# A change to a kernel

A Trainium2 kernel in Tile. Each change is traced through the code before it is run; then its result is given, and at the end why.

## The inputs

From the reference program:

~~~python
D_MODEL = 1024
BATCH = 1
SEQ = 512
DEPTH = 1
EPS = 1e-6
A_HEAD_DIM = 64
A_HEADS_PER_GROUP = 4
A_GROUPS = ((128, 1), (512, 4), (2048, 16))
A_HEADS = A_HEADS_PER_GROUP * len(A_GROUPS)
A_WIDTH = A_HEADS * A_HEAD_DIM
A_OUT = A_HEADS_PER_GROUP * A_HEAD_DIM
A_ROT_DIM = A_HEAD_DIM // 4
A_ROPE_THETA = 500000.0
B_HEADS = 8
B_NOPE = 64
B_ROPE = 32
B_QK = B_NOPE + B_ROPE
B_V = 64
B_Q_RANK = 512
B_KV_RANK = 256
B_ROPE_THETA = 10000.0
B_BLOCK = 128
B_OUT = B_HEADS * B_V
D_FF = 4 * D_MODEL
IN_A = 3 * A_WIDTH
IN_B = B_Q_RANK + B_KV_RANK + B_ROPE
IN_G = 2 * D_MODEL
IN_TOTAL = IN_A + IN_B + IN_G
CHUNK = 64
Q_BLOCK = 128
NEG_BIG = -1e30
EXP_CLIP = 60.0
D_MIX = D_MODEL
N_MIXERS = 4
GROUP_W = D_MIX // N_MIXERS
S5_CH = 16
S5_GROUPS = GROUP_W // S5_CH
S5_STATE = 64
S5_DT_MIN = 1e-3
S5_DT_MAX = 1e-1
HG_HEADS = 4
HG_DH = GROUP_W // HG_HEADS
FOX_HEADS = 4
FOX_DH = GROUP_W // FOX_HEADS
ML_HEADS = 4
ML_DH = GROUP_W // ML_HEADS
ML_CONV = 4
F32 = jnp.float32
def setup_inputs(seed=0):
    out = dict(first_inputs(seed))
    for name, value in second_inputs(seed + 1).items():
        if name != "x":
            out[name + "_2"] = value
    return out
def setup_inputs(seed=0):
    import zlib
    import numpy as np
    out = dict(_drawn_inputs(seed))
    spreads = {}
    factors = {'b_gate': 7.981,
     's5_lambda_re_2': 64.0,
     's5_c_re_2': 2.726,
     'mix_gain_2': 5.301,
     'ln_mix_pre_2': 3.481,
     'ln_mix_post_2': 4.694,
     'ln_ffn_pre_2': 4.369,
     'ln_ffn_post_2': 22.994,
     's5_b_re_2': 2.791,
     's5_b_im_2': 2.947,
     's5_c_im_2': 5.696}
    for name, (base, spread) in spreads.items():
        noise = np.random.default_rng([zlib.crc32(name.encode()), seed]).standard_normal(out[name].shape)
        drawn = base * np.exp(spread * noise) if base else spread * noise
        out[name] = jnp.asarray(drawn.astype(out[name].dtype))
    for name, factor in factors.items():
        out[name] = (out[name] * factor).astype(out[name].dtype)
    return out
~~~

## The kernel

This version passes the check below. Parts that the changes do not touch are left out, as marked.

~~~python
import math
from contextlib import ExitStack, contextmanager
import numpy as np
import concourse.bass as bass
import concourse.tile as tile
from concourse import mybir
from concourse._compat import with_exitstack
F32 = mybir.dt.float32
F32R = mybir.dt.float32r
BF16 = mybir.dt.bfloat16
U32 = mybir.dt.uint32
I32 = mybir.dt.int32
# ... lines 13 to 179 left out
def program(ctx: ExitStack, tc: tile.TileContext, A, out):
# ... lines 181 to 188 left out
    gpool = ctx.enter_context(tc.tile_pool(name="glob", bufs=1))
    psum = ctx.enter_context(tc.tile_pool(name="ps", bufs=1, space=bass.MemoryType.PSUM))
# ... lines 191 to 204 left out
    def acc():
        return psum.tile([128, 512], F32, name="acc", tag="acc", bufs=4)
    def mps():
        return psum.tile([128, 512], F32, name="mps", tag="mps", bufs=2)
    def ops():
        return psum.tile([128, 512], F32, name="ops", tag="ops", bufs=2)
# ... lines 211 to 225 left out
        tiles = []
# ... lines 227 to 230 left out
            tiles.append((new("wraw", F32, WB[0]), new("whi", F32R, WB[1]), new("wlo", F32R, WB[1]),
                          UOFF[key], n, len(r)))
# ... lines 233 to 254 left out
        PE.matmul(ps, lhsT=w[0], rhs=x[0], start=first, stop=False)
        PE.matmul(ps, lhsT=w[0], rhs=x[1], start=False, stop=False)
        PE.matmul(ps, lhsT=w[1], rhs=x[0], start=False, stop=last)
# ... lines 258 to 270 left out
    def lin(ps, w, xs, ts=ALL, ks=None):
# ... lines 272 to 274 left out
    def lin_fm(xs, keys, eng=DVE):
        ps = acc()
# ... lines 277 to 299 left out
    def layer(ms, keys, xs, sink, first=0, carry=None, last=0, post=None, nxt=None, ahead=(), late=None):
# ... lines 301 to 303 left out
        if head:
            before, pre = carry
            A, B = head[:len(head) // 2], head[len(head) // 2:]
            half = lambda i: (ops if i in spare else acc)()[:, 0:256]
# ... lines 308 to 349 left out
        if tail:
            ws = {m: wtile(keys(m)) for m in tail}
            pss = {m: acc() for m in tail}
# ... lines 353 to 455 left out
        ps = mps()
# ... lines 457 to 464 left out
        def sink(self, m, ps, ts, part=None):
# ... lines 466 to 488 left out
                h = gpool.tile([128, 4, 256], F32, name="hr", tag="hr", bufs=2)
# ... lines 490 to 549 left out
    def mix1(new):
# ... lines 551 to 568 left out
        zp = [acc() for _ in range(NZ)]
# ... lines 570 to 610 left out
        for m in range(8):
# ... lines 612 to 615 left out
            pa, pb = acc(), acc()
# ... lines 617 to 627 left out
    def mixers1(xs, zs, r_tm, rho, RX, rp, maskb, shpick):
        fill = Fill(2)
# ... lines 630 to 632 left out
        def proj_v(g):
# ... lines 634 to 636 left out
            for j in range(5 if g == 0 else 4):
                ps = acc()
# ... lines 639 to 656 left out
        def proj_qk(g, nm):
# ... lines 658 to 660 left out
            for j in range(4):
                ps = acc()
# ... lines 663 to 692 left out
        def proj_qr():
            us = ktiles([wunit("uqr")], 0, 256)
            for j in range(4):
                ps = acc()
# ... lines 697 to 712 left out
        def proj_vb():
            us = ktiles([wunit("uv")], 0, 512)
            for j in range(4):
                ps = acc()
# ... lines 717 to 719 left out
        def proj_pair(p):
            w = wtile([("uq", p)])
            ps = acc()
# ... lines 723 to 730 left out
            ps = acc()
# ... lines 732 to 740 left out
        class ItemA:
# ... lines 742 to 755 left out
            def scores(self):
# ... lines 757 to 759 left out
                S, self.P = acc(), u("P")
# ... lines 761 to 794 left out
            def out(self):
                g, jp, e = self.g, self.j0 // 2, self.e
                if (g, jp) not in pos:
                    pos[g, jp] = ops()
# ... lines 799 to 835 left out
        def combine_a():
            for a in range(2):
                ps = acc()
# ... lines 839 to 845 left out
        class ItemB:
            def __init__(self, p, i, e):
                self.p, self.i, self.e = p, i, e
            def scores(self):
# ... lines 850 to 852 left out
                S = acc()
# ... lines 854 to 866 left out
            def out(self):
                p, i, e = self.p, self.i, self.e
                if i == 0 and e == 0:
                    pos["b", p] = ops()
# ... lines 871 to 875 left out
                if i == 3 and e == 1:
# ... lines 877 to 880 left out
                    ends.append(lambda: self.end(o))
            def end(self, o):
                tp = mps()
                for i in range(4):
                    PE.transpose(tp[:, 128 * i:128 * i + 128], o[:, 128 * i:128 * i + 128], ident)
                OB.append(split(tp, nm="ob", tag="h"))
# ... lines 887 to 889 left out
        def gate(m, tag):
            w, ps = wtile([("G", m)]), acc()
# ... lines 892 to 904 left out
        for g in range(3):
            fill.plan.extend([proj_v(g), proj_qk(g, "q"), proj_qk(g, "k")])
        fill.plan.extend([mixed([proj_qr(), proj_vb()], (0, 0, 1, 0, 1, 0, 1, 1)), proj_pair(0)] + [gate(m, "g") for m in order[0:2]])
        fill(15)
# ... lines 909 to 917 left out
        for n in range(len(items) + 4):
            if n < len(items):
                if n >= 16 and (n - 16) % 8 == 0:
                    p = (n - 16) // 8
                    if p < 3:
                        fill.plan.append(proj_pair(p + 1))
                    else:
                        fill.plan.extend(gate(m, "z") for m in order[2:14])
                items[n].scores()
                fill(fills[n] if n < 16 else 1 if n % 8 in (1, 3) or n >= 40 and n % 2 else 0)
# ... lines 928 to 941 left out
        fill(2)
        for f in ends:
            f()
        fill.plan.extend(gate(m, "g") for m in order[14:16])
        while fill.plan:
            fill()
        return gates, OA, OB
    def groups(sizes, tiles, xs, sink, carry, down, hid, post, nxt, between=()):
# ... lines 950 to 1157 left out
    def mix2(carry, old, new, s5):
# ... lines 1159 to 1186 left out
        layer(list(range(8)), lambda m: [("out2", m)], Y, po.sink, ahead=ahead, late=lambda: NC.end(1),
              last=TAIL, post=po, nxt=nxt)
        return po, nxt
    def mixers2(xs, rt, rh, RX, first, s5, p2, pc, wglu, causal, hm, one256):
        def fm(nm, m, sink, eng=DVE):
            w, ps = wtile([(nm, m)], eng), acc()
            lin(ps, w, xs, ks=range(0, 4))
            yield
            lin(ps, w, xs, ks=range(4, 8))
            sink(m, ps)
            yield
        def tm(nm, sink, n=256, eng=DVE):
            us = wrows(nm, n, eng)
            for j in range(4):
                ps = acc()
                lin_tm(ps[:, 0:n], xs, tokpick(0, j), us, 0, n)
                sink(j, ps)
                yield
        fill = Fill()
        plan = fill.plan
        def traced(engine, since):
            ins = nc.cur_bb.bb.instructions
            k = next(k for k in reversed(range(len(ins))) if ins[k] is since)
            return [i for i in ins[k + 1:] if i.engine == engine and i.opcode == "Activation"]
        def last(engine):
            return next(i for i in reversed(nc.cur_bb.bb.instructions) if i.engine == engine)
        def two(nm, tag="u"):
            ts = [u(nm, tag=tag), u(nm, tag=tag)]
            return ts, [ts[j // 2][:, 256 * (j % 2):256 * (j % 2) + 256] for j in range(4)]
        f4 = lambda a: a.rearrange("p (b c) -> p b c", b=4)
        hsl = lambda h: slice(64 * h, 64 * h + 64)
        ACTE = mybir.EngineType.Activation
        mark = last(ACTE)
        UB = []
        for mt in range(2):
            UB.append(u("ub", tag="h"))
            for b in range(4):
                for i in range(4):
                    (ACT.copy if i % 2 else DVE.tensor_copy)(f4(UB[mt])[32 * i:32 * i + 32, b, :],
                                                             first["s5u", mt][32 * b:32 * b + 32, i:T:4])
        def s5_in(hb):
            v = []
            for c in range(2):
                ps = ops()
                for b in range(4):
                    PE.matmul(ps[:, 128 * b:128 * b + 128], lhsT=s5.VM[c][hb][:, 128 * b:128 * b + 128],
                              rhs=UB[hb][:, 128 * b:128 * b + 128], start=True, stop=True)
                v.append(ps)
            C, S = s5.CT[0][hb], s5.CT[1][hb]
            t = [u("s5w", tag="h") for _ in range(4)]
            DVE.tensor_tensor(t[0], v[0], C, op=OP.mult)
            DVE.tensor_tensor(t[1], v[1], S, op=OP.mult)
            DVE.tensor_tensor(t[2], v[1], C, op=OP.mult)
            DVE.tensor_tensor(t[3], v[0], S, op=OP.mult)
            POOL.tensor_tensor(t[0], t[0], t[1], op=OP.add)
            POOL.tensor_tensor(t[2], t[2], t[3], op=OP.subtract)
            DVE.tensor_tensor_scan(t[1], s5.RH[hb], t[0], 0.0, op0=OP.mult, op1=OP.add)
            DVE.tensor_tensor_scan(t[3], s5.RH[hb], t[2], 0.0, op0=OP.mult, op1=OP.add)
            DVE.tensor_tensor(t[0], t[1], C, op=OP.mult)
            DVE.tensor_tensor(t[2], t[3], S, op=OP.mult)
            DVE.tensor_tensor(t[1], t[1], S, op=OP.mult)
            DVE.tensor_tensor(t[3], t[3], C, op=OP.mult)
            X = [u("s5x") for _ in range(2)]
            for x in X:
                POOL.memset(f4(x)[:, :, 0:1], 0.0)
            POOL.tensor_tensor(f4(X[0])[:, :, 1:128], f4(t[0])[:, :, 0:127], f4(t[2])[:, :, 0:127], op=OP.subtract)
            POOL.tensor_tensor(f4(X[1])[:, :, 1:128], f4(t[1])[:, :, 0:127], f4(t[3])[:, :, 0:127], op=OP.add)
            return X
        gf = []
        def s5_out(hb, X):
            ps = ops()
            for b in range(4):
                c_ = slice(128 * b, 128 * b + 128)
                PE.matmul(ps[:, c_], lhsT=s5.TM[hb][:, c_], rhs=UB[hb][:, c_], start=True, stop=False)
                PE.matmul(ps[:, c_], lhsT=s5.CP[0][hb][:, c_], rhs=X[0][:, c_], start=False, stop=False)
                PE.matmul(ps[:, c_], lhsT=s5.CP[1][hb][:, c_], rhs=X[1][:, c_], start=False, stop=True)
            gf.append(u("gf"))
            for b in range(4):
                for i in range(4):
                    ACT.activation(gf[hb][32 * b:32 * b + 32, i:T:4],
                                   ps[32 * i:32 * i + 32, 128 * b:128 * b + 128], AF.Gelu_apprx_tanh)
        ya, ssa = [], SumSq()
        def s5_glu():
            wg = wglu.rearrange("p (k n) -> p k n", k=2)
            for m in range(2):
                ps = ops()
                for k in range(2):
                    PE.matmul(ps, lhsT=wg[:, k, 128 * m:128 * m + 128], rhs=gf[k], start=(k == 0), stop=(k == 1))
                y = u("ya")
                ACT.activation(y, ps, AF.Tanh, scale=0.5)
                DVE.scalar_tensor_tensor(y, y, 1.0, gf[m], op0=OP.add, op1=OP.mult)
                ssa.add(y)
                ya.append(y)
        def s5_norm():
            r = small(4, "r5", 1)
            rsq(r, ssa.sums(), 4 * 256)
            return r
        def s5_end(r):
            RA = spread(r)
            hg_ = CTX.cp.tile([128, 2], F32, name="hgain")
            DVE.tensor_scalar(hg_, pvc("mix_gain_2", 0, 2), 0.5, None, op0=OP.mult)
            YA = []
            for m in range(2):
                DVE.tensor_tensor(ya[m], ya[m], RA, op=OP.mult)
                YA.append(split(ya[m], hg_[:, m:m + 1], tag="g", nm="ya"))
            return YA
        def lower_bounds():
            lbt = CTX.cp.tile([128, 6], F32, name="lbt")
            lg = pvc("hgrn_lb_logits_2", 0, 2)
            DVE.tensor_tensor(lbt[:, 0:2], lg, lg, op=OP.subtract)
            ACT.activation(lbt[:, 0:2], lbt[:, 0:2], AF.Exp)
            DVE.reciprocal(lbt[:, 2:4], lbt[:, 0:2])
            DVE.tensor_tensor(lbt[:, 0:2], lbt[:, 0:2], lbt[:, 2:4], op=OP.mult)
            DVE.tensor_tensor(lbt[:, 2:4], lbt[:, 0:2], lbt[:, 0:2], op=OP.subtract)
            DVE.tensor_scalar(lbt[:, 2:4], lbt[:, 2:4], 0.0, None, op0=OP.max)
            DVE.tensor_scalar(lbt[:, 4:6], lbt[:, 2:4], -1.0, 1.0, op0=OP.mult, op1=OP.add)
            return lbt[:, 2:4], lbt[:, 4:6]
        hk, hf, b64, EX = [None] * 2, [None] * 2, [None] * 2, {}
        hq = [first["hq", m] for m in range(2)]
        def decay(m):
            z = first["hf", m]
            l1, w = u("hl1"), u("hw")
            ACT.activation(l1, z, AF.Abs)
            ACT.activation(l1, l1, AF.Exp, scale=-1.0)
            ACT.activation(l1, l1, AF.Ln, bias=1.0)
            DVE.tensor_scalar(w, z, -1.0, 60.0, op0=OP.mult, op1=OP.min)
            ACT.activation(w, w, AF.Exp)
            ACT.activation(w, w, AF.Ln, scale=lb[:, m:m + 1], bias=1.0)
            POOL.tensor_tensor(w, w, l1, op=OP.subtract)
            DVE.scalar_tensor_tensor(w, z, 0.0, w, op0=OP.min, op1=OP.add)
            DVE.scalar_tensor_tensor(l1, z, 0.0, l1, op0=OP.max, op1=OP.add)
            ACT.activation(l1, l1, AF.Exp, scale=-1.0)
            DVE.tensor_scalar(l1, l1, olb[:, m:m + 1], None, op0=OP.mult)
            hk[m] = l1
            hf[m] = w
        def hscan(m, seg):
            b = u("hb")
            for t0 in range(0, T, seg):
                DVE.tensor_tensor_scan(b[:, t0:t0 + seg], one256[:, 0:seg], hf[m][:, t0:t0 + seg], 0.0,
                                       op0=OP.mult, op1=OP.add)
            return b
        def coarse(m):
            b64[m] = hscan(m, 64)
            for L in (256, 128, 64):
                n = T // (2 * L)
                v4 = lambda a: a.rearrange("p (n s l) -> p n s l", n=n, s=2)
                b = b64[m] if L == 64 else hscan(m, L)
                E = u("hE", tag="h") if L == 64 else b
                b4, e4 = v4(b), v4(E)
                end = CTX.sp.tile([128, 4], F32, name="end", tag="end", bufs=3)[:, 0:n]
                DVE.tensor_copy(end, b4[:, :, 0, L - 1])
                POOL.tensor_tensor(e4[:, :, 0], b4[:, :, 0], end[:, :, None].to_broadcast([128, n, L]),
                                   op=OP.subtract)
                ACT.activation(e4[:, :, 0], e4[:, :, 0], AF.Exp, scale=-1.0)
                ACT.activation(e4[:, :, 1], b4[:, :, 1], AF.Exp)
                EX[L, m] = E
                DVE.tensor_tensor(e4[:, :, 0], e4[:, :, 0], v4(hk[m])[:, :, 0], op=OP.mult)
                DVE.tensor_tensor(e4[:, :, 1], e4[:, :, 1], v4(hq[m])[:, :, 1], op=OP.mult)
        G = CTX.cp.tile([128, 4, 12], F32, name="G")
        _, HV = two("hv", "g")
        def hi_sink(j, ps):
            ACT.activation(HV[j], ps[:, 0:256], AF.Copy, scale=rt[:, j:j + 1])
            DVE.scalar_tensor_tensor(G[:, j, :], ps[:, 256:268], rt[:, j:j + 1], pc("gb"), op0=OP.mult, op1=OP.add)
        LS2 = CTX.cp.tile([128, 4, 12], F32, name="LS2")
        CB = CTX.cp.tile([128, 4, 8], F32, name="CB")
        EM = CTX.cp.tile([128, 4, 4], F32, name="EM")
        def gates_log():
            LS = CTX.cp.tile([128, 4, 12], F32, name="LS")
            ACT.activation(LS, G, AF.Abs)
# ... lines 1356 to 1449 left out
        def s256_scores():
            ts = {}
            for e in range(2):
                rr = slice(64 * e, 64 * e + 64)
                for s in range(2):
                    ps = acc()
# ... lines 1456 to 1468 left out
        def s128_scores():
            ts = []
            for e in range(2):
                rr = slice(64 * e, 64 * e + 64)
                ps = acc()
# ... lines 1474 to 1481 left out
        def s128_out(ts):
            for e in range(2):
                for m in range(2):
                    h = 2 * m + e
                    for j in (1, 3):
                        PE.matmul(reg(j, h), lhsT=ts[e][:, 256 * m + 128 * (j // 2):256 * m + 128 * (j // 2) + 128],
                                  rhs=HV[j - 1][:, hsl(h)], start=start(j), stop=False)
        M2 = []
        def s64_scores():
            for e in range(2):
                rr = slice(64 * e, 64 * e + 64)
                ps = acc()
                for m in range(2):
                    for j in range(4):
                        PE.matmul(ps[0:64, 256 * m + 64 * j:256 * m + 64 * j + 64],
                                  lhsT=EX[64, m][rr, 128 * j:128 * j + 64],
                                  rhs=EX[64, m][rr, 128 * j + 64:128 * j + 128], start=True, stop=True)
                M2.append(u("s64"))
                ACT.copy(M2[e][0:64], ps[0:64])
# ... lines 1501 to 1503 left out
        def diag_mm(ops_, mask):
            for e in range(2):
                rr = slice(64 * e, 64 * e + 64)
                ps = acc()
# ... lines 1508 to 1536 left out
        class Headnorm:
# ... lines 1538 to 1555 left out
            def end(self, i):
                tp = mps()
                for a in range(2):
                    for j in range(2):
                        PE.transpose(tp[:, 256 * a + 128 * j:256 * a + 128 * j + 128],
                                     self.O[i][:, 256 * j + 128 * a:256 * j + 128 * a + 128], ident)
                for a in range(2):
                    g = pvc("mix_gain_2", self.gi + a)
                    hi, lo = (x[:, HALF[i]] for x in self.res[a])
                    src = tp[:, 256 * a:256 * a + 256]
                    ACT.activation(hi, src, AF.Copy, scale=g)
                    DVE.scalar_tensor_tensor(lo, src, g, hi.bitcast(F32), op0=OP.mult, op1=OP.subtract)
# ... lines 1568 to 1573 left out
        def d_scores(h, ncm, blocks, ST):
            m, e = h // 2, h % 2
            rr = slice(64 * e, 64 * e + 64)
            for i in blocks:
                t0, n = 128 * i, T - 128 * i
                ps = acc()
# ... lines 1580 to 1587 left out
                POOL.affine_select(out=E[:, 0:128], in_=E[:, 0:128], pattern=[[1, 128]], compare_op=OP.is_ge,
                                   fill=0.0, base=0, channel_multiplier=-1)
# ... lines 1590 to 1596 left out
        def d_end(m, po, MO):
            for jb in range(2):
                pv_ = po[jb][:, 0:260].rearrange("p (j h d) -> p j h d", j=2, h=2)
                dn = small(4, "dn", 3)
                dnv = dn.rearrange("p (j h) -> p j h", j=2)
                ACT.activation(dnv[:, :, :, None], pv_[:, :, :, 64:65], AF.Abs)
                DVE.tensor_tensor(dnv, dnv, EM[:, 2 * jb:2 * jb + 2, 2 * m:2 * m + 2], op=OP.max)
                DVE.reciprocal(dn, dn)
                DVE.tensor_tensor(MO[jb].rearrange("p (j h d) -> p j h d", j=2, h=4)[:, :, 2 * m:2 * m + 2, :],
                                  pv_[:, :, :, 0:64], dnv[:, :, :, None].to_broadcast([128, 2, 2, 64]), op=OP.mult)
        def c_scores(i, h, P, fl):
            n = 128 * i + 128
            if h == 0:
                fl[i] = small(4, "fl", 3)
            S = acc()
            PE.matmul(S[:, 0:n], lhsT=fqk["fq", h][0:97, 128 * i:n], rhs=fqk["fk", h][0:97, 0:n],
                      start=True, stop=False)
            PE.matmul(S[:, 128 * i:n], lhsT=identb, rhs=causal, start=False, stop=True)
            mx = small(1, "mxf", 6)
            DVE.tensor_reduce(mx, S[:, 0:n], axis=AX.X, op=OP.max, negate=True)
            P[i, h] = u("P", tag="h")
            ACT.activation(P[i, h][:, 0:n], S[:, 0:n], AF.Exp, bias=mx, accum_out=fl[i][:, h:h + 1])
        def c_turn(i, h, P, PT):
            n = 128 * i + 128
            tp = mps()
            for kt in range(i + 1):
                PE.transpose(tp[:, 128 * kt:128 * kt + 128], P[i, h][:, 128 * kt:128 * kt + 128], ident)
            PT[i, h] = u("PT", tag="g")
            (ACT.copy if h % 2 else DVE.tensor_copy)(PT[i, h][:, 0:n], tp[:, 0:n])
        def c_out(i, h, PT, po):
            if h == 0:
                po[i] = ops()
            for kt in range(i + 1):
                PE.matmul(po[i][:, 64 * h:64 * h + 64], lhsT=PT[i, h][:, 128 * kt:128 * kt + 128],
                          rhs=FV[kt][:, 64 * h:64 * h + 64], start=(kt == 0), stop=(kt == i))
        def c_end(i, po, fl, FOj):
            DVE.reciprocal(fl[i], fl[i])
            DVE.tensor_tensor(FOj[i].rearrange("p (h d) -> p h d", h=4),
                              po[i][:, 0:256].rearrange("p (h d) -> p h d", h=4),
                              fl[i][:, :, None].to_broadcast([128, 4, 64]), op=OP.mult)
        plan.extend([tm("hi", hi_sink, 268, POOL), tm("mv", mv_sink, 256, POOL), tm("fv", fv_sink, 256, POOL)])
        plan.append(tm("hg", hg_sink))
        plan.extend([fm("mq", m, conv(0, mq)) for m in range(2)] + [fm("mk", m, conv(1, mk)) for m in range(2)])
        plan.extend([fm("fq", m, fox_sink("fq")) for m in range(2)] + [fm("fk", m, fox_sink("fk")) for m in range(2)])
        plan.append(tm("mo", mo_sink))
        fill(2)
        X0 = s5_in(0)
        with tc.issue_after(mark):
            sets = nc.scalar.preload_act_table_set("natural_log_exp_and_others")
        with tc.issue_after(sets.ins):
            lb, olb = lower_bounds()
            for m in range(2):
                decay(m)
            fill(2)
            gates_log()
            X1 = s5_in(1)
            for m in range(2):
                coarse(m)
        logs = traced(ACTE, sets.ins)
        def logged(f):
            with ExitStack() as st:
                for i in logs:
                    st.enter_context(tc.issue_after(i))
                f()
        fill(4)
        FC = gates_1()
        fill(2)
        logged(lambda: s5_out(0, X0))
        fill(1)
        Frow = gates_2(FC)
        fill(1)
        cm = gates_2b()
        fill(1)
        logged(lambda: s5_out(1, X1))
        gates_3(cm)
        fill(4)
        po = [ops(), ops()]
        reg = lambda j, h: po[j // 2][:, 256 * (j % 2) + 64 * h:256 * (j % 2) + 64 * h + 64]
        s = s256_scores()
        fill(1)
# ... lines 1677 to 1687 stand in the diff
        diag_mm([(hk[m], hq[m]) for m in range(2)], 0)
        for li, L in enumerate((1, 2, 4, 8, 16, 32)):
            fill(1 if li < 4 else 0)
            diag_mm(level(L), li + 1)
            if li == 0:
                YA = s5_end(r)
        for e in range(2):
            DVE.tensor_copy(M2[e][64:128], SSd[e][64:128])
        fill(1)
        HO, _ = two("ho", "h")
        for i in range(2):
            for j in (2 * i, 2 * i + 1):
                for h in range(4):
                    m, e = h // 2, h % 2
                    cd = slice(256 * m + 64 * j, 256 * m + 64 * j + 64)
                    o, end = reg(j, h), j % 2 == 1 and h == 3
                    PE.matmul(o[0:64], lhsT=SSd[e][0:64, cd], rhs=HV[j][0:64, hsl(h)], start=False, stop=end)
                    PE.matmul(o[64:128], lhsT=M2[e][:, cd], rhs=HV[j][:, hsl(h)], start=False, stop=end)
            (ACT.copy if i else DVE.tensor_copy)(HO[i], po[i])
        NB = Headnorm(HO, lambda o, i: DVE.tensor_tensor(o, o, SGt[i], op=OP.mult), rh, 2, "yb")
        fill(1)
        MO, _ = two("mo")
        ST, dpo = {}, {}
        half = CTX.cp.tile([128, 4], F32, name="half")
        POOL.memset(half, 0.5)
        ncm = d_rows(0)
        fill(1)
        for n in range(5):
            if n < 4:
                d_scores(n, ncm, (0, 1), ST)
                fill(1)
                d_scores(n, ncm, (2, 3), ST)
                if n < 3:
                    ncm = d_rows(n + 1)
            if n in (0, 1):
                NB.part(n)
                fill(1)
            if n:
                if n % 2:
                    dpo = [ops(), ops()]
                d_out(n - 1, ST, dpo)
                if n % 2 == 0:
                    d_end(n // 2 - 1, dpo, MO)
            if n in (2, 3):
                NB.end(n - 2)
        while len(plan) > 1:
            fill(1)
        ND = Headnorm(MO, lambda o, i: DVE.scalar_tensor_tensor(o, SOt[i], 1.0, o, op0=OP.add, op1=OP.mult),
                      half, 6, "yd")
        FO, FOj = two("fo", "h")
        NC = Headnorm(FO, None, None, 4, "yc")
        Y = YA + NB.res + ND.res + NC.res
        ahead = []
        def out_ahead(m):
            w, ps = wtile([("out2", m)]), acc()
            ahead.append((ps, w))
            for ks in ((0, 1, 2), (3, 4, 5)):
                lin(ps, w, Y, ks=ks)
                yield
        items = [(i, h) for i in (0, 1, 3, 2) for h in range(4)]
        P, PT, cpo, cfl = {}, {}, {}, {}
        for n in range(len(items) + 4):
            if n < len(items):
                c_scores(*items[n], P, cfl)
            elif n == len(items):
                plan.extend(out_ahead(m) for m in range(4))
            fill(1 if n < 4 or n >= len(items) else 0)
            if 3 <= n < len(items) + 3:
                c_turn(*items[n - 3], P, PT)
# ... lines 1757 to 1770 stand in the diff
                        NC.end(0)
        while plan:
            fill(1)
        return Y, NC, ahead
    def ffn2(carry, old, new):
        pre = carry[1]
        pre.rows()
        R = pre.R
        hid, sil = {}, {}
        def sink(key, ps, ts):
            nm, m = key
            if nm == "gate":
                if m not in sil:
                    sil[m] = u("sil")
                a = sil[m][:, ts]
                DVE.tensor_tensor(a, ps, R[:, ts], op=OP.mult)
                ACT.activation(a, a, AF.Silu)
                return
            if m not in hid:
                hid[m] = u("hidh", F32R, tag="g"), u("hidl", F32R, tag="g")
            hi, lo = (t[:, ts] for t in hid[m])
            a = sil[m][:, ts]
            DVE.tensor_tensor(a, a, ps, op=OP.mult)
            ACT.copy(hi, a)
            DVE.tensor_tensor(lo, a, hi.bitcast(F32), op=OP.subtract)
        po = Post("ln_ffn_post_2", old, new, pre.r)
        groups(FF2, lambda m: [("gate", m), ("up", m)], pre.xs, sink, carry, lambda m, g: ("down", m, g), hid, po, None)
        po.spread(HALF[1])
        po.apply(HALF[1], None)
    hd = [dram.tile([128, KD, T], F32, name=f"hd{i}") for i in range(3)]
    with phase("m1", u=9, z=12):
        carry = mix1(hd[0])
    s5 = S5()
    with phase("f1", u=3, hid=14, s5=6):
        carry = ffn1(carry, hd[0], hd[1], [s5.scalars, lambda: s5.maps(0), lambda: s5.maps(1), s5.tables])
    with phase("m2", u=19):
        carry = mix2(carry, hd[1], hd[2], s5)
    with phase("f2", u=6):
        ffn2(carry, hd[2], out)
def kernel(**inputs):
    import concourse.bacc as bacc
    from concourse.bass_utils import run_bass_kernel_spmd
    arrays = pack(inputs)
    nc = bacc.Bacc("TRN2", target_bir_lowering=False, num_devices=1)
    aps = {n: nc.dram_tensor(f"in_{n}_dram", a.shape, mybir.dt.from_np(a.dtype), kind="ExternalInput").ap()
           for n, a in arrays.items()}
    o = nc.dram_tensor("out_0_dram", (128, KD, T), F32, kind="ExternalOutput").ap()
    with tile.TileContext(nc, schedule_with_timeline_sim=True) as tc:
        program(tc, aps, o)
    r = run_bass_kernel_spmd(nc, [{f"in_{n}_dram": a for n, a in arrays.items()}], core_ids=[0])
    got = r.results[0]["out_0_dram"]
    return np.ascontiguousarray(got.transpose(2, 1, 0).reshape(1, T, D))
~~~

## The check

Each version is built for the chip and then run in the instruction-level simulator with its race detector on. The run must end, and the outputs must be finite and agree with the reference within bounds. A version can fail by a data race, a semaphore race, a deadlock, NaN or inf, wrong values, a read of memory that it has not written, or a refusal by the build. The simulator fills memory that was never written with NaN and refuses most reads of bytes that still belong to an earlier tile. Tile gives a tile its slot at its first write; tiles of one tag take their slots in the order in which the code first writes them, while other ready work may be reordered; a deadlock over slots is found when the kernel is built.

## Change 1, to the kernel above

~~~diff
--- before.py
+++ after.py
@@ -1677,11 +1677,11 @@
         s256_out(s)
         fill(1)
         s = s128_scores()
+        fill(1)
+        s128_out(s)
+        s64_scores()
         s5_glu()
         tanh = last(ACTE)
-        s128_out(s)
-        s64_scores()
-        fill(1)
         with tc.issue_after(tanh):
             ACT.activation(EM, EM, AF.Exp, scale=-1.0)
         r = s5_norm()
@@ -1757,14 +1757,14 @@
             if n == 4:
                 ND.part(0)
                 ND.part(1)
+            if n == 12:
+                ND.end(0)
+                ND.end(1)
             if n >= 4:
                 i, h = items[n - 4]
                 c_out(i, h, PT, cpo)
                 if h == 3:
                     c_end(i, cpo, cfl, FOj)
-                    if i == 0:
-                        ND.end(0)
-                        ND.end(1)
                     if i in (1, 2):
                         NC.part(i // 2)
                     if i == 3:
~~~

### Trace

1. The diff, hunk by hunk.
 - Hunk 1: one `fill(1)`, `s128_out(s)` and `s64_scores()` now precede `s5_glu()`. Touched: PSUM tags `ops` (2 buffers) and `acc` (4), tag `u` tiles `s64` and `ya`, and `tanh`.
 - Hunk 2: `ND.end(0)` and `ND.end(1)` move from n = 7, after `c_end(0,...)`, to n = 12, before `c_out`. Touched: `mps` (2), the `ND.res` tiles and the MO tiles.

2. Hunk 1, the `tanh` anchor. `tanh = last(ACTE)` still follows `s5_glu()` directly, and the last Activation instruction that `s5_glu` itself traces is the `AF.Tanh` of m = 1, unless the unseen `SumSq.add` emits one. The EM exponential is queued behind it. EM is next read in `d_end`, far below. The anchor is sound.

3. Hunk 1, the data. `s5_glu` reads `gf[0]` and `gf[1]`, both written by `s5_out` earlier. `s128_out(s)` reads `ts` of `s128_scores`, and `s` is not rebound between. `s64_scores` writes M2, read later. No read precedes its write.

4. Hunk 1, who holds the `ops` banks. `po = [ops(), ops()]` makes two tiles of a two-slot tag. Each takes its slot at its first write. `reg(j, h)` picks `po[j // 2]`. The body of `s256_out` is left out; scores over blocks of 256 with T = 512 naturally target j = 2, 3, which is po[1]. `s128_out` is printed: `for j in (1, 3)`, so j = 1 writes po[0] and j = 3 writes po[1].
 Before the change the sequence fits: po[1] in one slot, then `s5_glu` m = 0 in the other, freed after Tanh, then m = 1 there, freed, then po[0] at `s128_out`.

5. The same count after the change. `s128_out` writes po[0] and po[1], so both slots are held whatever `s256_out` wrote. Then `s5_glu` executes `ps = ops()` and `PE.matmul(ps, ..., rhs=gf[k], ...)`. This first write needs a third slot. The earlier `s5_in` and `s5_out` banks are older and offer nothing more: the tag has two slots in all. The write must wait for po[0] or po[1] to be released.

6. When is a po tile released? Its last reader is `(ACT.copy if i else DVE.tensor_copy)(HO[i], po[i])`, after the final matmuls `lhsT=SSd[e][0:64, cd]` and `lhsT=M2[e][:, cd]`. These need every `diag_mm` of the levels 0 and 1, 2, ..., 32.
 Question: can that work simply be scheduled ahead of the waiting `s5_glu` matmul? Where other ready work may be reordered, a wait on one bank alone is not a cycle. A cycle needs something on the path to HO that must follow `s5_glu`.

7. Tag order supplies such a link. `y = u("ya")` is first written by Tanh reading the blocked `ps`. Tiles of tag `u` are first written in code order, so every later `u` tile stands behind `ya`. Projections run by the later `fill(1)` calls evacuate `acc` banks into sinks, and `diag_mm` takes `ps = acc()` in the same four-slot tag; a sink held behind `ya` keeps its bank. SSd is built by the `diag_mm` calls after `s5_glu`; its allocation and that of `level(L)` are left out.

8. A second link is `YA = s5_end(r)` at li = 0. It needs `ya` and `r`, and its `split(..., tag="g")` first-writes `g` tiles. Any later `g` tile in the levels 2 to 32 stands behind it. HO is tag `h`. Thus the chain would be: `s5_glu` ps waits for po, po for HO's copy, that copy for SSd, and SSd for tiles or banks queued behind `ya` or YA. The left-out lines decide which edge closes first, but several tags offer one.

9. Hunk 2. `out_ahead` is planned at n = 16 and reads `Y` with ks up to 5, which includes ND.res; n = 12 precedes it. `ND.part` ran at n = 4. `end` uses `mps` and frees each tile after its copies; `c_turn` at n = 12 follows the same pattern, and its bank is traced before the new calls. MO's tiles live longer, but the P and PT tiles do not use tag `u`. Nothing here holds both `mps` slots.

10. Weighing. Hunk 2 holds. Hunk 1 asks for a third `ops` bank while two unfinished accumulators own both, and their completion lies beyond first writes that must follow the blocked one. The forecast is a slot deadlock found at the build. The remaining doubt is the unseen tags of SSd and the level tiles.

Verdict before the run: it deadlocks (chance of passing: 7 in 100).

### Result

The version deadlocked.

~~~text
DeadlockException: Deadlock detected!
Tile hr_11599 (needed by I-11600, InstDMACopy from kernel.py::490) is waiting for a slot of tag 'hr' (without tag= or offset=, a tile's tag is its name) of pool 'glob' (bufs=2); all of that tag's slots are held by hr_11375, hr_11377.
Tile whi_10271 (needed by I-10274, InstTensorCopy from kernel.py::242) is waiting for a slot of tag 'whi' (without tag= or offset=, a tile's tag is its name) of pool 'w' (bufs=5); all of that tag's slots are held by whi_10079, whi_10175, whi_9603, whi_9756, whi_9990.
Tile wraw_10895 (needed by I-10898, InstDMACopy from kernel.py::236) is waiting for a slot of tag 'wraw' (without tag= or offset=, a tile's tag is its name) of pool 'w' (bufs=3); all of that tag's slots are held by wraw_10270, wraw_10403, wraw_10409.
Tile ops_9520 (needed by I-9521, InstMatmult from kernel.py::1274) is waiting for a slot of tag 'ops' (without tag= or offset=, a tile's tag is its name) of pool 'ps' (bufs=2); all of that tag's slots are held by ops_9377, ops_9378.
Tile hE_9843 (needed by I-9844, InstTensorTensor from kernel.py::1529) is waiting for a slot of tag 'h' of pool 'glob' (bufs=8); all of that tag's slots are held by hE_9621, hE_9627, hE_9707, hE_9713, hE_9774, hE_9780, sg_9233, sg_9234.
If the tiles on a line above must be live at the same time, raise bufs= for their tag or give some of them another tag.
  line 1818, in kernel: with tile.TileContext(nc, schedule_with_timeline_sim=True) as tc:
~~~

## Trying a fix

Step 5 found it: `ops_9520` is the bank of `s5_glu`, refused because `ops_9377` and `ops_9378`, the pair of `po`, hold both slots of `ops`. A repair must get `s5_glu` its bank before `s128_out` first-writes po[0]; the `fill(1)` can stay ahead.

~~~diff
--- before.py
+++ after.py
@@ -1678,9 +1678,9 @@
         fill(1)
         s = s128_scores()
+        s5_glu()
+        tanh = last(ACTE)
         fill(1)
         s128_out(s)
         s64_scores()
-        s5_glu()
-        tanh = last(ACTE)
         with tc.issue_after(tanh):
             ACT.activation(EM, EM, AF.Exp, scale=-1.0)
~~~

`s5_glu` again takes and frees its banks before po[0] is written, so two `ops` slots suffice. `tanh` still names its last activation. The moved `fill(1)` and hunk 2 remain. The risks are a left-out sink that holds one more tile while the 128 scores live, and `ND.end` at n = 12, which keeps the MO tiles longer and was hidden by the first deadlock. Both look small, so a pass is likely. Chance of passing: 87 in 100.

The patched version passed the check.

The run confirms that the restored order cures the fault; the patched version was not run on a chip. It gives up hunk 1's move of `s5_glu()` behind `s128_out(s)` and `s64_scores()`, but keeps the earlier `fill(1)` and hunk 2, which no run tested alone. "A repair must get `s5_glu` its bank before" is too strong: a bank of another PSUM tag, asked for inside `s5_glu`, is another place to mend.

## Why change 1 failed

The rule is the stated check's: a tile takes its slot at its first write, and a deadlock over slots is found at the build. Before the change, `s5_glu` came first. Very likely only `po[1]` had been written by then, since `s256_out` is left out, so one bank served both trips of `m` in turn. The message also prints a wait of `hE_9843` for a slot of tag `h`, at line 1529, which is left out. Whether the cycle closes through this tag is not shown, as the lines that would show the edge are not printed.

On a chip. The build stops while the instructions are being ordered, so no program exists and nothing reaches a chip.

The trace in hindsight. The forecast was right, and step 5 decided it. Step 6 named the releasing copy correctly and asked for a closing edge.

Steps 7 and 8 offered edges through tags `u`, `g` and `acc`. The message prints no wait on any of these; the tag of pool `glob` that it prints in this region is `h`. Those steps rested on left-out lines, as did the remark on `s256_out` in step 4, and step 8 conceded that the unseen lines decide.

The result settles the doubt over whether reordering could get round the wait. It does not test hunk 2 alone, but the patched version keeps that move and passed.

To carry over. When long-lived tiles, such as accumulators, are moved to be first written before a temporary of the same tag, count the slots held at that temporary's first write, then follow the release of the long-lived tiles for work that cannot finish without the temporary.
